# A change to a kernel

A Trainium2 kernel in raw Bass. Each change is traced through the code before it is run; then its result is given, and at the end why.

## The inputs

From the reference program:

~~~python
D_MODEL = 1024
BATCH = 1
SEQ = 256
DEPTH = 2
A_HEADS = 4
A_HEAD_DIM = 128
D_A = A_HEADS * A_HEAD_DIM
CHUNK = 128
B_GROUPS = 4
D_B = D_MODEL - D_A
B_CONV = 3
D_IN_AB = 2 * D_A + 3 * D_B
D_RNN = D_MODEL
LRU_HEADS = 8
LRU_HEAD_DIM = D_RNN // LRU_HEADS
C_CONV = 4
LRU_C = 8.0
N_GROUPS = 4
EXPERTS_PER_GROUP = 8
N_EXPERTS = N_GROUPS * EXPERTS_PER_GROUP
TOP_K = 2
D_EXPERT = 512
MOE_BLOCK = 128
N_EVEN = (DEPTH + 1) // 2
N_ODD = DEPTH // 2
EPS = 1e-6
POOL_WINDOWS = (2, 4, 8, 16)
POOL_GROUPS = len(POOL_WINDOWS)
POOL_GROUP_DIM = D_MODEL // 8
POOL_DIM = POOL_GROUPS * POOL_GROUP_DIM
POOL_WMAX = max(POOL_WINDOWS)
HEAD_DIM = 64
N_Q_HEADS = D_MODEL // 128
N_KV_HEADS = 2
GQA_GROUP = N_Q_HEADS // N_KV_HEADS
ATTN_DIM = N_Q_HEADS * HEAD_DIM
KV_DIM = N_KV_HEADS * HEAD_DIM
WINDOW = 128
BLOCK = 128
ROPE_THETA = 500000.0
ROT_DIM = HEAD_DIM // 4
N_BRANCHES = 2
IN_DIM = POOL_DIM + ATTN_DIM + 2 * KV_DIM + N_BRANCHES * D_MODEL
D_FF = 2816
def setup_inputs(seed=0):
    out = dict(first_inputs(seed))
    for name, value in second_inputs(seed + 1).items():
        if name != "x":
            out[name + "_2"] = value
    return out
def setup_inputs(seed=0):
    import zlib
    import numpy as np
    out = dict(_drawn_inputs(seed))
    spreads = {}
    factors = {'c_b_a': 8.0,
     'c_b_x': 5.849,
     'moe_b_rg': 4.089,
     'q_norm_2': 8.0,
     'k_norm_2': 8.0,
     'sinks_2': 46.118}
    for name, (base, spread) in spreads.items():
        noise = np.random.default_rng([zlib.crc32(name.encode()), seed]).standard_normal(out[name].shape)
        drawn = base * np.exp(spread * noise) if base else spread * noise
        out[name] = __import__('jax').numpy.asarray(drawn.astype(out[name].dtype))
    for name, factor in factors.items():
        out[name] = (out[name] * factor).astype(out[name].dtype)
    return out
~~~

## The kernel

This version passes the check below. Parts that the changes do not touch are left out, as marked.

~~~python
import numpy as np
import concourse.bass as bass
from concourse import mybir
from concourse.alu_op_type import AluOpType as ALU
F32 = mybir.dt.float32
I32 = mybir.dt.int32
BF16 = mybir.dt.bfloat16
F32R = mybir.dt.float32r
ACTF = mybir.ActivationFunctionType
X = mybir.AxisListType.X
P = 128
D = 1024
KD = D // P
T = 256
# ... lines 15 to 18 left out
N_GROUPS, PER_GROUP = 4, 8
N_EXP = N_GROUPS * PER_GROUP
D_EXP = 512
FE = D_EXP // P
CAP = 32
QUAD = P // CAP
QUADS = N_EXP // QUAD
# ... lines 26 to 31 stand in the diff
WINDOWS = (2, 4, 8, 16)
EDGE = max(WINDOWS)
ROT = HD // 4
HALF_ROT = ROT // 2
NEG = -1e30
RING = 6
CHUNK = 256
RING_F = KD * CHUNK
EXP_F = KD * D_EXP
WORK_F = 8912
SCRATCH_F = 10080
def constant_table():
    i = np.arange(P)
    parts = [("ident", np.eye(P)), ("ones", np.ones((P, P))), ("mean", np.full((P, P), 1.0 / D))]
    parts.append(("causal", (i[None, :] <= i[:, None]) * 1.0))
    parts.append(("before", (i[:, None] < i[None, :]) * 1.0))
    parts.append(("eps", np.full((P, 1), EPS)))
    parts.append(("iota", np.tile(np.arange(CAP, dtype=np.float64), (P, 1))))
    parts.append(("rank", np.tile(PER_GROUP - np.arange(PER_GROUP), (P, 1))))
# ... lines 51 to 56 left out
    parts.append(("rcount", np.tile(cnt.reshape(1, -1), (P, 1))))
# ... lines 58 to 64 left out
    return where, np.concatenate([v for _, v in parts], axis=1).astype(np.float32)
def small_layout():
    cols = [("norm_mix_g", 2 * KD), ("norm_ffn_g", 2 * KD), ("norm_final_g", KD),
# ... lines 68 to 73 left out
    for name, n in cols:
        where[name] = (at, n)
        at += n
    return where, at
def dense_chunks():
    def cols(n, l, c0, w=CHUNK):
        return lambda f: of_rows(f(n, l)[:, c0:c0 + w])
    def of_rows(w):
# ... lines 82 to 89 stand in the diff
        return lambda f: f(n, l)[:, c0:c0 + 512].reshape(2, 4, HD, 512).swapaxes(1, 2).reshape(P, -1)
    chunks = []
    chunks += [(("ab", j), wide("ab_w_in", 0, 2 * CHUNK, j), j > 0) for j in range(2)]
    chunks += [(("ab", 2 + j), cols("ab_w_in", 0, c * CHUNK), True) for j, c in enumerate((0, 1, 6, 7, 8, 9, 4, 5))]
    chunks += [(("ab", 10 + c), cols("ab_w_out", 0, c * CHUNK), True) for c in range(4)]
    chunks += [(("lru", c), cols("c_w_in", 0, (4 + c) * CHUNK), c > 0) for c in range(4)]
# ... lines 96 to 109 stand in the diff
            chunks += [((s, 2 + j), cols("w_in_2", l, c * CHUNK), True) for j, c in enumerate([4, 0, 1] + list(range(5, 13)))]
            chunks.append(((s, "pool_w"), heads_of("pool_w_2", l), False))
            chunks += [((s, "wp", c), cols("w_pool_branch_2", l, c * 512, 512), True) for c in range(2)]
            chunks += [((s, "wa", c), attn_rows("w_attn_branch_2", l, c * 512), True) for c in range(2)]
            chunks += [((s, 13 + c), cols("w_out_2", l, c * CHUNK), True) for c in range(4)]
    return chunks
# ... lines 116 to 119 left out
    def up(self, *event):
        self.n += self.step
        self.at[event] = self.n
        return self.sem
# ... lines 124 to 128 left out
    def wait_ge(self, signal, *event):
        value = signal.value(event)
        if self.seen.get(signal.name, 0) < value:
            self.seen[signal.name] = value
            self.e.wait_ge(signal.sem, value)
def build(nc, a, out, known):
    G, V, S, TE = nc.gpsimd, nc.vector, nc.scalar, nc.tensor
    PE, ACT, DVE, POOL, SP = (Waiting(e) for e in (nc.tensor, nc.scalar, nc.vector, nc.gpsimd, nc.sync))
    mm = nc.tensor.matmul
# ... lines 138 to 142 left out
    products = signal("products")
    rounded = signal("rounded")
    acted = signal("acted")
    remainder = signal("remainder")
    vec = signal("vec")
# ... lines 148 to 158 left out
    cw, _ = constant_table()
# ... lines 160 to 163 left out
    def place(name, n, dt=F32, at=None):
        if at is None:
            at = top[0]
            top[0] += (4 * n + 63) // 64 * 64
        return nc.alloc_sbuf_tensor_at(name, [P, n], dt, offset=at)[:, :], at
    def k_view(ap, n):
        return ap.rearrange("p (k n) -> p k n", n=n)
    consts, consts_at = place("consts", n_const)
    small, _ = place("small", n_small)
    xflat, _ = place("xT", KD * T)
    hflat, h_at = place("hT", KD * T)
    xT, hT = k_view(xflat, T), k_view(hflat, T)
    work, work_at = place("work", WORK_F)
    rinv, _ = place("rinv", T + 8)
    root_inverse, rinv, of_token = rinv, rinv[:, 0:T], rinv[:, T:T + TT]
    both = [place(n, KD)[0] for n in ("gain_both", "gain_squared")]
    most_tokens, _ = place("most_tokens", 2, I32)
    zeros, _ = place("zeros", 256, F32)
    zeros = nc.alloc_sbuf_tensor_at("zeros16", [P, 512], BF16, offset=_)[:, :]
    rank_of = nc.alloc_sbuf_tensor_at("rank_of16", [P, 2 * P], BF16, offset=consts_at + 4 * cw["causal"][0])[:, :]
    before16, ones16 = rank_of[:, 0:P], rank_of[:, P:2 * P]
    probe, _ = place("probe", 1)
    n_route = KD * (N_GROUPS + N_EXP)
    routers, _ = place("routers", 2 * n_route)
    w_route = [k_view(routers[:, l * n_route:(l + 1) * n_route], N_GROUPS + N_EXP) for l in range(2)]
    dense, dense_at = place("dense_ring", RING * RING_F)
    dense_ring = [dense[:, s * RING_F:(s + 1) * RING_F] for s in range(RING)]
    ring3, ring3_at = place("expert_ring_a", 3 * EXP_F)
    lent, lent_at = place("expert_ring_b", 3 * EXP_F)
    spare_place, spare_at = place("spare_place", EXP_F)
    assert top[0] <= nc.sbuf_top
    expert_ring = [m[:, s * EXP_F:(s + 1) * EXP_F] for m in (ring3, lent) for s in range(3)]
    extra = [dense[:, s * EXP_F:(s + 1) * EXP_F] for s in range(3)]
    further_places = [work[:, 0:EXP_F], spare_place]
    w_halves = [[place(f"w_{h}{i}", RING_F, F32R, where + 4 * j * RING_F)[0] for j, h in enumerate(("hi", "lo"))]
                for i, where in enumerate((lent_at, lent_at + 8 * RING_F, spare_at))]
# ... lines 200 to 207 stand in the diff
    again_done = {(l, tag): (nc.alloc_semaphore(f"pe_{tag}{l}"), nc.alloc_semaphore(f"act_{tag}{l}"),
                             nc.alloc_semaphore(f"dve_{tag}{l}"),
                             [nc.alloc_semaphore(f"matrix{s}_{tag}{l}") for s in range(RING)],
                             nc.alloc_semaphore(f"shift_{tag}{l}"))
                  for l in range(2) for tag in ("more", "rest")}
    turns = nc.alloc_semaphore("turns")
# ... lines 214 to 237 left out
    silu_g, hidT, hid = ([wk(2 * P) for _ in range(2)] for _ in range(3))
# ... lines 239 to 252 left out
    def rows(m):
        return m.rearrange("p a (r j) -> p (a r) j", j=PER_GROUP)
# ... lines 255 to 263 left out
    hid_f = [work[:, (2 + i) * GF * T:(3 + i) * GF * T] for i in range(2)]
# ... lines 265 to 295 left out
    chunks = dense_chunks()
# ... lines 297 to 300 left out
    halves_of = {key: n % 2 for n, key in enumerate(early)} | {key: n % 3 for n, key in enumerate(halved[len(early):])}
    held_by, held_before = {}, {}
    for key in halved:
# ... lines 304 to 312 left out
        return key[1] in ("d", "wp", "wa") or key[0] in AS_COLUMNS and key[1] in (0, 1)
# ... lines 314 to 322 left out
    STAGES = ["ab", "moe0", "lru", "moe1", "f10", "m0", "f20", "f11", "m1", "f21"]
# ... lines 324 to 326 left out
    before = dict(zip(STAGES, ["in"] + STAGES))
# ... lines 328 to 335 left out
    def after_of(s):
        return STAGES[STAGES.index(s) + 1] if s != STAGES[-1] else None
# ... lines 338 to 349 left out
    def seq(ins, *event):
        ins.then_inc(vec.up(*event), 1)
        DVE.e.wait_ge(vec.sem, vec.n)
        DVE.seen[vec.name] = vec.n
# ... lines 354 to 356 left out
    def pair(ap, q):
        return ap[:, 2 * q:2 * q + 2, :]
    whole_h = view(work, 0, KD)
    def two(b):
        return b.rearrange("p (f t) -> p f t", f=2)
# ... lines 362 to 364 left out
    LAST_PAIR = 2 * QUADS - 1
    FIRST_XS_BANK = (0, 1, 6, 7)
    def places(l):
# ... lines 368 to 379 left out
        last, after = {}, []
# ... lines 381 to 385 left out
    def number_of(pr, s):
        first = (LAST_PAIR - 1) * RING
# ... lines 388 to 391 left out
    def numbered(n):
        first = (LAST_PAIR - 1) * RING
# ... lines 394 to 411 left out
    def pe_program(_):
        emptied = [()] * 8
        def claim(b, *by):
            if emptied[b]:
                PE.wait_ge(*emptied[b])
            emptied[b] = by
# ... lines 418 to 422 left out
        def triple(o, w, x, start, stop, **kw):
            mm(o, w[0], x[0], start=start, stop=False, **kw)
            mm(o, w[0], x[1], start=False, stop=False, **kw)
            return mm(o, w[1], x[0], start=False, stop=stop, **kw)
# ... lines 427 to 440 left out
        def tile_products(key, b, ready, x=h_halves, ks=range(KD), between=None):
            w = weights(key)
            for f in range(2):
                if f and between:
                    between()
                PE.wait_ge(remainder, key, f)
# ... lines 447 to 451 left out
        def rows_in_steps(key, b, ready, steps, x=h_halves, said=None):
# ... lines 453 to 464 left out
        def split_products(key, b, s, between=None):
# ... lines 466 to 477 left out
        def split_by_rows(key, b, s):
# ... lines 479 to 485 left out
            for f in range(2):
                PE.wait_ge(remainder, key, f)
                for k in range(KD):
                    ins = mm(bank[b + f][:, 0:T], w[1][:, f, k, :], h_halves[0][:, k, :], start=False, stop=k == KD - 1,
                             skip_group_check=True)
# ... lines 491 to 513 left out
        def project(s, first, ready, ks=range(KD), x=h_halves, steps=((0, 1, 2, 3, 4, 5), (6, 7))):
            after = after_of(s)
# ... lines 516 to 661 left out
        def moe(l):
# ... lines 663 to 678 left out
            mm(b7[:, 2 * N_EXP:3 * N_EXP], ones16, chosen[:, 1, :], start=False, stop=True).then_inc(
# ... lines 680 to 695 left out
        def gate_up(pr, m, matrix, ks=range(KD)):
# ... lines 697 to 706 left out
        def down(pr, x, f, w, b, cols, parts):
            c = (f % 2) * P + x * 2 * CAP + (f // 2) * CAP
            r0 = (2 * pr + x) * CAP
            w = w.rearrange("p (q f n) -> p q f n", f=FE, n=CHUNK)
            return mm(bank[b][r0:r0 + CAP, cols], hidT[pr][:, c:c + CAP], w[:, parts, f, :], start=f == 0, stop=f == FE - 1)
# ... lines 712 to 726 left out
        def gates_of(l, pair, m):
            matrix = []
            for x in range(2):
                where, event = matrix_event(l, pair, 2 * m + x)
                PE.wait_ge(event, l, pair, 2 * m + x)
# ... lines 732 to 769 left out
        def quad(l, qd):
# ... lines 771 to 781 left out
            for pr in range(2):
# ... lines 783 to 786 left out
                PE.wait_ge(vec, "hid", l, qd, pr)
                claim(4, vec, "hidT", l, qd, pr)
                transposes(4, hid[pr]).then_inc(products.up("hidT", l, qd, pr), 1)
# ... lines 790 to 802 left out
                down_pair(pr, matrix).then_inc(products.up("down", l, 2 * qd + pr), 1)
# ... lines 804 to 813 left out
        def last_downs(l):
            matrix = [matrix_event(l, LAST_PAIR - 1 + pr, 4 + x)[0] for pr in range(2) for x in range(2)]
            for q in range(4):
# ... lines 817 to 822 left out
                ins.then_inc(products.up("down", l, LAST_PAIR, *((q,) if q < 3 else ())), 1)
# ... lines 824 to 838 left out
        def further(l, tag, passes):
            fp, fa, fv, fm, _ = again_done[l, tag]
            with TE.Fori(0, passes) as p:
                with TE.Fori(0, QUADS) as g:
# ... lines 843 to 849 left out
                    for pr in range(2):
# ... lines 851 to 855 left out
                        transposes(4, hid[pr]).then_inc(fp, 1)
# ... lines 857 to 860 left out
                    for q, b in enumerate((5, 0, 1, 4)):
# ... lines 862 to 864 left out
        def ffn(s):
            def gate_up_of(g):
                mean_in = ("g", 1) if s == "f10" else None
                for kind, b in GLU_BANK.items():
                    key = (s, kind[0], g)
                    for f in range(2):
                        claim(b + f, *((acted, "part") if key in AS_LOADED else (vec, "joined")), s, kind, g)
                    if key in AS_LOADED:
                        first_products(s, b)
                    else:
                        if (kind, g) == ("gate", 0):
                            split_by_rows(key, b, s)
                            continue
# ... lines 878 to 908 stand in the diff
                b = 1 + j if j < 3 else 6 + j % 2
                if j < 2:
                    if j == 0:
                        claim(1, acted, "qkv", s, 0)
                        claim(2, acted, "qkv", s, 1)
# ... lines 914 to 916 left out
                elif j == 2:
# ... lines 918 to 953 left out
            PE.wait_ge(remainder, "poolY", s, 3)
# ... lines 955 to 983 left out
            PE.wait_ge(remainder, "oT", s, 1)
# ... lines 985 to 987 left out
        def branch(s, br, i):
# ... lines 989 to 991 left out
            PE.wait_ge(remainder, key, 1)
            w = [k_view(m, 512) for m in w_halves[halves_of[key]]]
            b = BRANCH_BANK[br][i]
            claim(b, vec, "merge", s, br, i)
            for f in range(2):
                for k in range(4):
                    ins = triple(bank[b][:, f * T:(f + 1) * T], [v[:, k, (2 * q + f) * P:(2 * q + f + 1) * P] for v in w],
# ... lines 999 to 1004 left out
                lru()
        for l in range(2):
            ffn(f"f1{l}")
            mix(l)
            ffn(f"f2{l}")
# ... lines 1010 to 1017 stand in the diff
    def act_program(_):
        probes = [0]
        def table(function):
            if probes[0]:
                ACT.wait_ge(acted, "probe", probes[0])
            probes[0] += 1
            S.activation(probe[:, :], zeros[:, 0:2].bitcast(F32), function).then_inc(acted.up("probe", probes[0]), 1)
        def hi(key, halves=(0, 1)):
            ACT.wait_ge(dense_loaded[place_of[key]], *key)
            for f in halves:
                if held_before[key]:
                    ACT.wait_ge(products, *used(held_before[key], f))
                if key[0] in ("lru", "f10"):
                    where = ("b", halves_of[key]) if halves_of[key] < 2 else ("w", 1)
                    ACT.wait_ge(products, *last_of(0 if key[0] == "lru" else 1, *where))
                S.copy(half_of(key, f, 0), tile_of(slot(key), key, f)).then_inc(rounded.up(key, f), 1)
        def square_for_tokens(s, q):
# ... lines 1035 to 1037 left out
            S.activation(pair(squares_of_moe, q), pair(xT, q), ACTF.Square).then_inc(acted.up("sq", s, q), 1)
        def gained(s, q):
            ACT.wait_ge(*x_event(s, q))
            if s == "lru":
                ACT.wait_ge(products, *last_of(0, "b", 2))
            elif s == "f10":
                ACT.wait_ge(products, *last_of(1, "b", 2))
                ACT.wait_ge(vec, "gain_both")
            elif halves_free[s]:
                ACT.wait_ge(products, *halves_free[s])
            for k in (2 * q, 2 * q + 1):
                S.activation(h_halves[0][:, k, :], xT[:, k, :], ACTF.Copy, scale=GAIN[s][:, k:k + 1]).then_inc(
                    rounded.up("h", s, k), 1)
        def whole(s, ks=range(KD)):
            for k in ks:
# ... lines 1053 to 1055 left out
                S.activation(whole_h[:, k, :], xT[:, k, :], ACTF.Copy, scale=GAIN[s][:, k:k + 1]).then_inc(
                    acted.up("whole", s, k), 1)
        def squares(s):
# ... lines 1059 to 1062 left out
            for q in range(4):
                S.activation(pair(hT, q), pair(xT, q), ACTF.Square).then_inc(acted.up("sq", s, q), 1)
# ... lines 1065 to 1068 left out
        def ab():
# ... lines 1070 to 1085 left out
            for j in range(2):
                hi(("ab", 4 + j))
                ACT.wait_ge(vec, "us", j)
                S.activation(pair(ab_y, j), pair(ab_y, j), ACTF.Gelu_apprx_tanh).then_inc(acted.up("u", j), 1)
            ACT.wait_ge(products, "wsT")
            S.copy(wsT.rearrange("p h t -> p (h t)"), bank[2]).then_inc(acted.up("wsT"), 1)
# ... lines 1092 to 1102 left out
            for q in (0, 2, 1, 3):
                ACT.wait_ge(products, ("ab", 9), *(("rows", q) if q < 3 else (1,)))
                ACT.wait_ge(vec, *(("yb", q - 2) if q > 1 else ("ya", 2 * q + 1)))
                S.copy(pair(h_halves[0], q), pair(ab_y, q)).then_inc(rounded.up("y", q), 1)
            hi(("ab", 11))
            project("ab", 10, [("ab", 12), ("ab", 13)])
        def project(s, first, ahead):
            after = after_of(s)
# ... lines 1111 to 1118 left out
        def lru():
# ... lines 1120 to 1134 left out
            def gates(g):
# ... lines 1136 to 1144 left out
                for h in (2 * g, 2 * g + 1):
                    less = lru_cst[:, 1, h:h + 1]
                    ins = S.activation(hT[:, h, :], lru_ra[:, h, :], ACTF.Tanh, bias=less, scale=less)
                ins.then_inc(acted.up("less", g), 1)
                ACT.wait_ge(acted, "less", g)
# ... lines 1150 to 1166 left out
            for g in range(4):
                ACT.wait_ge(vec, "factor", g)
                S.activation(pair(hT, g), pair(hT, g), ACTF.Sqrt).then_inc(acted.up("root", g), 1)
            for j in range(4):
                ACT.wait_ge(vec, "scaled_gate", j)
                S.activation(pair(lru_gate, j), pair(lru_gate, j), ACTF.Gelu_apprx_tanh).then_inc(acted.up("gelu", j), 1)
            hi(("lru", 10))
            hi(("lru", 11))
            for g in range(4):
                ACT.wait_ge(vec, "gy", g)
                ACT.wait_ge(products, ("lru", 7), 1)
                S.copy(pair(h_halves[0], g), pair(lru_gate, g)).then_inc(rounded.up("gy", g), 1)
# ... lines 1179 to 1208 left out
        def quad(l, qd):
            if qd:
                ACT.wait_ge(products, "gather", l, qd, 0)
                ACT.wait_ge(products, "gu", l, 2 * qd - 1, 1)
                S.copy(xs[:, 0:4, :].rearrange("p k c -> p (k c)"), bank[0]).then_inc(acted.up("xs", l, qd), 1)
            else:
                for i, b in enumerate(FIRST_XS_BANK):
                    ACT.wait_ge(products, "gather", l, 0, i)
                    S.copy(xs[:, 2 * i:2 * i + 2, :].rearrange("p k c -> p (k c)"), bank[b][:, 0:2 * P]).then_inc(
# ... lines 1218 to 1221 left out
            S.copy(spread, bank[5][:, 0:T]).then_inc(acted.up("spread", l, qd), 1)
            for pr in range(2):
                ACT.wait_ge(products, "gu", l, 2 * qd + pr, 1)
                if qd:
                    ACT.wait_ge(vec, "hid", l, qd - 1, pr)
# ... lines 1227 to 1229 left out
            if qd == QUADS - 1:
                for q in range(4):
                    ACT.wait_ge(products, "down", l, LAST_PAIR, *((q,) if q < 3 else ()))
                    S.copy(y_slots[:, q * CHUNK:(q + 1) * CHUNK], bank[LAST_Y_BANK[q]][:, 0:CHUNK]).then_inc(
                        acted.up("y", l, qd, q), 1)
                return
            ACT.wait_ge(products, "down", l, 2 * qd + 1)
            S.copy(y_slots[:, 0:512], bank[6]).then_inc(acted.up("y", l, qd), 1)
# ... lines 1238 to 1243 left out
        def further(l, tag, passes):
            fp, fa, fv, _, _ = again_done[l, tag]
            with S.Fori(0, passes) as p:
                with S.Fori(0, QUADS) as g:
                    it = p * QUADS + g
                    S.wait_ge(fp, it * 10 + 1)
                    S.copy(xs[:, 0:4, :].rearrange("p k c -> p (k c)"), bank[0]).then_inc(fa, 1)
                    S.wait_ge(fp, it * 10 + 3)
                    S.copy(spread, bank[5][:, 0:T]).then_inc(fa, 1)
# ... lines 1253 to 1256 left out
                    S.copy(y_slots[:, 0:512], bank[6]).then_inc(fa, 1)
                    S.wait_ge(fv, it * 14 + 14)
        def ffn(s):
            if s == "f10":
                whole(s)
            hi((s, "u", 0))
            if s == "f10":
                for q in range(4):
                    gained(s, q)
                squares(s)
            def part(kind, n):
                b = GLU_BANK[kind]
                ACT.wait_ge(products, (s, kind[0], n), 1)
                if (s, kind, n) == ("f10", "gate", 0):
                    ins = S.copy(silu_f[0], bank[b])
                else:
                    if n > (s == "f10" and kind == "gate"):
                        ACT.wait_ge(vec, "joined", s, kind, n - 1)
                    ins = S.copy(two(part_f[kind]), ps[:, b:b + 2, T:2 * T])
                ins.then_inc(acted.up("part", s, kind, n), 1)
            def silu(n):
                ACT.wait_ge(vec, "gate", s, n)
# ... lines 1279 to 1287 stand in the diff
            hi((s, "u", 1))
            part("up", 0)
# ... lines 1290 to 1317 stand in the diff
            S.activation(mean_of, mean_of, ACTF.Sqrt).then_inc(acted.up("rms_final"), 1)
        def exps(s, blk):
            nm, sk, sm = stat[:, 0:8], stat[:, 16:24], stat[:, 24:32]
            ACT.wait_ge(vec, "max", s, blk)
            for h in range(N_Q):
                S.activation(prob[blk][:, h, :], prob[blk][:, h, :], ACTF.Exp, bias=nm[:, h:h + 1],
# ... lines 1324 to 1340 left out
        def mix(l):
            s = f"m{l}"
            coming = [(s, j) for j in range(2, 13)] + [(s, "wp", 0), (s, "wp", 1)]
            for j in range(13):
                if j == 10:
                    for b in range(2):
# ... lines 1347 to 1350 left out
                        ins.then_inc(rounded.up("poolY", s, b), 1)
# ... lines 1352 to 1382 left out
            for b in (0, 2, 4):
                ACT.wait_ge(products, "pT", s, b)
                S.copy(pT[:, 4 * b * P:4 * (b + 1) * P], bank[PT_BANK[b]]).then_inc(acted.up("pT", s, b), 1)
            hi((s, "wa", 0))
            for q in range(2):
                ACT.wait_ge(products, "oT", s)
                S.copy(oT[0][:, 2 * q:2 * q + 2, :], two(bank[4 + q])).then_inc(rounded.up("oT", s, q), 1)
            hi((s, "wa", 1))
            hi((s, 13))
            for q in range(4):
# ... lines 1393 to 1395 left out
                S.copy(pair(y_halves[0], q), pair(merged, q)).then_inc(rounded.up("merged", s, q), 1)
# ... lines 1397 to 1406 left out
    def dve_program(_):
        def lo(key, halves=(0, 1)):
            for f in halves:
                DVE.wait_ge(rounded, key, f)
                V.tensor_tensor(half_of(key, f, 1), tile_of(slot(key), key, f), half_of(key, f, 0).bitcast(F32),
                                ALU.subtract).then_inc(remainder.up(key, f), 1)
        def lo_pair(event, halves, src, q):
            DVE.wait_ge(rounded, *event)
            V.tensor_tensor(pair(halves[1], q), pair(src, q), pair(halves[0], q).bitcast(F32),
                            ALU.subtract).then_inc(remainder.up(*event), 1)
        def less(s, q):
            for k in (2 * q, 2 * q + 1):
                DVE.wait_ge(rounded, "h", s, k)
                DVE.wait_ge(*x_event(s, q))
                V.scalar_tensor_tensor(h_halves[1][:, k, :], xT[:, k, :], GAIN[s][:, k:k + 1], h_halves[0][:, k, :].bitcast(F32),
                                       ALU.mult, ALU.subtract).then_inc(remainder.up("h", s, k), 1)
# ... lines 1423 to 1435 left out
        def add_to_x(s, q, b, scale):
            if s == "f10":
                DVE.wait_ge(vec, "x_final", 2 * q + 1)
            xs_ = xflat[:, q * 2 * T:(q + 1) * 2 * T]
            V.scalar_tensor_tensor(xs_, bank[b], scale, xs_, ALU.mult, ALU.add).then_inc(vec.up("x", s, q), 1)
        def project(s, first, ahead, scale):
            for j in range(4):
                if j < len(ahead):
                    lo(ahead[j])
                DVE.wait_ge(products, (s, first + j), 1)
# ... lines 1446 to 1448 left out
                else:
                    for k in (2 * j, 2 * j + 1):
                        DVE.wait_ge(vec, "x", s, j)
                        V.tensor_scalar(hT[:, k, :], xT[:, k, :], GAIN[after_of(s)][:, k:k + 1], None, ALU.mult).then_inc(
# ... lines 1453 to 1460 left out
        def ab():
# ... lines 1462 to 1475 left out
            V.tensor_copy(before16, C("before")).then_inc(vec.up("before16"), 1)
            V.tensor_copy(ones16, C("ones")).then_inc(vec.up("ones16"), 1)
            sums, less_mean, std, less_std = (ab_stat[:, i:i + 2] for i in (0, 4, 8, 10))
            for j, b in enumerate((3, 4)):
                DVE.wait_ge(products, ("ab", 2 + j), 1)
                V.tensor_tensor(pair(ab_y, j), two(bank[b]), over_tiles(rinv), ALU.mult).then_inc(vec.up("us", j), 1)
# ... lines 1482 to 1509 left out
            V.tensor_tensor(pair(ab_y, 2), two(bank[3]), pair(ab_acc, 0), ALU.mult).then_inc(vec.up("yb", 0), 1)
# ... lines 1511 to 1526 left out
            V.tensor_tensor(pair(ab_y, 3), two(bank[4]), pair(ab_acc, 1), ALU.mult).then_inc(vec.up("yb", 1), 1)
# ... lines 1528 to 1680 left out
        def weigh(l):
# ... lines 1682 to 1689 left out
            first, second = one1[:, :, of_groups], one2[:, :, of_groups]
# ... lines 1691 to 1722 left out
        def quad(l, qd):
# ... lines 1724 to 1740 left out
            for pr in range(2):
# ... lines 1742 to 1744 left out
                hid_of(pr).then_inc(vec.up("hid", l, qd, pr), 1)
                DVE.wait_ge(products, "hidT", l, qd, pr)
                if qd:
                    DVE.wait_ge(products, "down", l, 2 * (qd - 1) + pr)
                V.tensor_copy(hidT[pr], bank[4][:, 0:2 * P]).then_inc(vec.up("hidT", l, qd, pr), 1)
            if qd < QUADS - 1:
                DVE.wait_ge(products, "down", l, 2 * qd + 1)
# ... lines 1752 to 1771 left out
        def further(l, tag, passes):
            fp, fa, fv, _, shift = again_done[l, tag]
# ... lines 1774 to 1798 left out
        def final_squares():
            DVE.wait_ge(vec, "gain_squared")
            for k in range(KD):
                DVE.wait_ge(acted, "sq", "f10", k // 2)
# ... lines 1803 to 1808 left out
        def mean_final():
            DVE.wait_ge(products, "ms", "f10")
# ... lines 1811 to 1815 left out
        def x_final():
            DVE.wait_ge(acted, "rms", "f10")
            seq(V.reciprocal(rinv_final, root[:, 0:T]))
            for k in range(KD):
                V.scalar_tensor_tensor(xT[:, k, :], xT[:, k, :], FINAL[:, k:k + 1], rinv_final, ALU.mult, ALU.mult).then_inc(
                    vec.up("x_final", k), 1)
        def ffn(s):
            if s == "f10":
                lo((s, "u", 0), (0,))
                for q in range(4):
                    less(s, q)
# ... lines 1827 to 1829 left out
            def joined(kind, n):
                b, to = GLU_BANK[kind], (silu_f if kind == "gate" else hid_f)[n % 2]
                if n >= 2:
                    DVE.wait_ge(vec, "hid", s, n - 2)
                    DVE.wait_ge(rounded, "hid", s, n - 2)
                    DVE.wait_ge(remainder, "hid", s, n - 2)
                DVE.wait_ge(acted, "part", s, kind, n)
                V.tensor_tensor(two(to), ps[:, b:b + 2, 0:T], two(part_f[kind]), ALU.add).then_inc(vec.up("joined", s, kind, n), 1)
            def scaled(kind, n):
                to = (silu_f if kind == "gate" else hid_f)[n % 2]
                DVE.wait_ge(*((acted, "part") if (s, kind, n) == ("f10", "gate", 0) else (vec, "joined")), s, kind, n)
                V.tensor_tensor(two(to), two(to), over_tiles(rinv), ALU.mult).then_inc(vec.up(kind, s, n), 1)
            def hidden(n):
# ... lines 1843 to 1854 stand in the diff
            if s == "f10":
                final_squares()
                joined("up", 0)
                mean_final()
                lo((s, "u", 1), (0,))
# ... lines 1860 to 1862 left out
            else:
                joined("gate", 0)
                lo((s, "u", 1))
                joined("up", 0)
                reciprocal_later(s)
# ... lines 1868 to 1898 stand in the diff
            mf = ms.rearrange("p a u -> p (a u)")
            DVE.wait_ge(acted, "qk_sq", s)
            seq(V.tensor_reduce(mf, sf, X, ALU.add))
            seq(V.tensor_scalar(mf, mf, 1.0 / HD, EPS, ALU.mult, ALU.add), "qk_ms", s)
            yield
# ... lines 1904 to 1959 left out
        def mix(l):
# ... lines 1961 to 1964 left out
            for j in range(13):
# ... lines 1966 to 1973 left out
                elif 3 <= j < 5:
# ... lines 1975 to 1977 left out
                    V.tensor_tensor(uT[:, 2 * (j - 3):2 * (j - 3) + 2, EDGE:], two(bank[b]), over_tiles(rinv), ALU.mult).then_inc(
                        vec.up("u", s, j), 1)
                elif j >= 5:
                    b, c = 6 + j % 2, 2 * (j - 5)
                    DVE.wait_ge(products, (s, j), 1)
                    V.tensor_tensor(sig[:, c:c + 2, :], two(bank[b]), over_tiles(rinv), ALU.mult).then_inc(
# ... lines 1984 to 1994 left out
                elif j == 10:
                    next(own)
                    for g in range(4):
                        DVE.wait_ge(rounded, "poolY", s, g // 2)
                        V.scalar_tensor_tensor(poolY[1][:, g, :], bank[g // 2][:, (g % 2) * T:(g % 2 + 1) * T],
                                               small_of("pool_scale_2", l * 4 + g, 1), poolY[0][:, g, :].bitcast(F32),
                                               ALU.mult, ALU.subtract).then_inc(remainder.up("poolY", s, g), 1)
# ... lines 2002 to 2010 left out
            for q in range(2):
                DVE.wait_ge(rounded, "oT", s, q)
                V.tensor_tensor(oT[1][:, 2 * q:2 * q + 2, :], two(bank[4 + q]), oT[0][:, 2 * q:2 * q + 2, :].bitcast(F32),
                                ALU.subtract).then_inc(remainder.up("oT", s, q), 1)
# ... lines 2015 to 2062 left out
    def sp_program(_):
# ... lines 2064 to 2072 left out
        def dense_load(n):
            key = order[n]
            if n >= RING:
                old = order[n - RING]
                if old in splits:
                    SP.wait_ge(remainder, old, 1)
# ... lines 2079 to 2102 left out
        def piece(l, n, i, parts, said_by=None, last=None):
# ... lines 2104 to 2142 left out
        def further(l, tag, passes):
            fp, fa, fv, fm, _ = again_done[l, tag]
# ... lines 2145 to 2174 left out
        for l in range(2):
            last = order.index(("ab", 13) if l == 0 else ("lru", 11)) + 1
# ... lines 2177 to 2225 left out
def lay_out(inputs):
# ... lines 2227 to 2247 left out
    chunks = dense_chunks()
    dense = np.zeros((len(chunks), P, RING_F), np.float32)
    for i, (_, layout, _) in enumerate(chunks):
# ... lines 2251 to 2256 left out
    for _ in range(2):
# ... lines 2258 to 2270 left out
~~~

## The check

Each version is built for the chip and then run in the instruction-level simulator with its race detector on. The run must end, and the outputs must be finite and agree with the reference within bounds. A version can fail by a data race, a semaphore race, a deadlock, NaN or inf, wrong values, a read of memory that it has not written, or a refusal by the build. The simulator fills memory that was never written with NaN and refuses most reads of bytes that still belong to an earlier tile.

## Change 1, to the kernel above

~~~diff
--- before.py
+++ after.py
@@ -26,6 +26,9 @@
 D_FF = 2816
 GF = 2
 N_GRP = D_FF // P // GF
+N_F = D_FF // P
+E_ROWS = -(-N_F // KD)
+LAST_OF_FFN = [("e", 0), ("e", 1), ("d", N_GRP // 2), ("e", 2), ("e", 3), ("e", 4), ("e", 5)]
 HD = 64
 N_Q, N_KV = 8, 2
 N_HEADS = N_Q + N_KV
@@ -82,8 +85,11 @@
         return w.reshape(-1, P, w.shape[1]).swapaxes(0, 1).reshape(P, -1)
     def wide(n, l, c0, half):
         return lambda f: of_rows(f(n, l)[half * D // 2:(half + 1) * D // 2, c0:c0 + 2 * CHUNK])
-    def rows(n, l, g):
-        return lambda f: of_rows(f(n, l)[g * GF * P:(g + 1) * GF * P])
+    def first_columns(n, l, j):
+        return lambda f: of_rows(f(n, l)[j * D // 2:(j + 1) * D // 2, 0:D // 2])
+    def last_columns(n, l, i):
+        c, r = divmod(i, E_ROWS)
+        return lambda f: of_rows(f(n, l)[r * D:(r + 1) * D, D // 2 + c * CHUNK:D // 2 + (c + 1) * CHUNK])
     def heads_of(n, l):
         return lambda f: f(n, l).swapaxes(0, 1).reshape(P, -1)
     def attn_rows(n, l, c0):
@@ -96,14 +102,18 @@
     chunks += [(("lru", n), heads_of(n, 0), False) for n in ("c_w_a", "c_w_x")]
     chunks += [(("lru", 4 + c), cols("c_w_in", 0, c * CHUNK), True) for c in range(4)]
     chunks += [(("lru", 8 + c), cols("c_w_out", 0, c * CHUNK), c >= 2) for c in range(4)]
-    ffn_order = [("g", 0), ("u", 0), ("g", 1), ("u", 1)]
+    ffn_order = []
     for n in range(N_GRP):
-        ffn_order += [("d", n)] + ([("g", n + 2), ("u", n + 2)] if n + 2 < N_GRP else [])
+        ffn_order += [("g", n), ("u", n)] + ([("d", n // 2 - 1)] if n and n % 2 == 0 else [])
+    ffn_order += LAST_OF_FFN
     for l in range(2):
         for s, w in ((f"f1{l}", "w_ffn1"), (f"m{l}", None), (f"f2{l}", "w_ffn2")):
             if w:
                 for kind, g in ffn_order:
-                    piece = rows(w + "_down_2", l, g) if kind == "d" else cols(w + "_gu_2", l, g * CHUNK + (D_FF if kind == "u" else 0))
+                    if kind in "de":
+                        chunks.append(((s, kind, g), (first_columns, last_columns)[kind == "e"](w + "_down_2", l, g), True))
+                        continue
+                    piece = cols(w + "_gu_2", l, g * CHUNK + (D_FF if kind == "u" else 0))
                     chunks.append(((s, kind, g), piece, (s, kind, g) != ("f10", "g", 0)))
                 continue
             chunks += [((s, j), wide("w_in_2", l, 2 * CHUNK, j), True) for j in range(2)]
@@ -200,8 +210,8 @@
     h_both, _ = place("h_both", 2 * KD * T, F32R, lent_at + 16 * RING_F)
     h_pairs = k_view(h_both, 2 * T)
     h_halves = [h_pairs[:, :, j * T:(j + 1) * T] for j in range(2)]
-    hid_halves = [[place(f"hid_{h}{i}", GF * T, F32R, ring3_at + 4 * (2 * i + j) * GF * T)[0]
-                   for j, h in enumerate(("hi", "lo"))] for i in range(2)]
+    hid_both, _ = place("hid_both", N_F * 2 * T, F32R, ring3_at)
+    hid_pairs = k_view(hid_both, 2 * T)
     scratch, _ = place("scratch", SCRATCH_F, F32, ring3_at + 16 * GF * T)
     ps = nc.alloc_psum_tensor("ps", [P, 8, 512], F32)
     bank = [ps[:, b, :] for b in range(8)]
@@ -878,31 +888,50 @@
                         split_products(key, b, s, (lambda: square_mean(s, 7)) if key[1:] == mean_in else None)
                 if g == 0 and not mean_in:
                     square_mean(s, 7)
-            def down(g):
-                key, x = (s, "d", g), hid_halves[g % 2]
+            def first_columns(j):
+                key = (s, "d", j)
+                w = [k_view(m, D // 2) for m in w_halves[halves_of[key]]]
+                if j == 0:
+                    for dt in range(4):
+                        claim(4 + dt, vec, "x", s, dt // 2)
+                for h in range(2 if 4 * j + 4 <= N_F else 1):
+                    fs = (2 * h, 2 * h + 1)
+                    PE.wait_ge(remainder, "hid", s, 2 * j + h)
+                    PE.wait_ge(rounded, key, h)
+                    for dt in range(4):
+                        for f in fs:
+                            mm(bank[4 + dt], w[0][:, f, dt * P:(dt + 1) * P], hid_pairs[:, 4 * j + f, :], start=j == f == 0,
+                               stop=False, skip_group_check=True)
+                    PE.wait_ge(remainder, key, h)
+                    for dt in range(4):
+                        for f in fs:
+                            ins = mm(bank[4 + dt][:, 0:T], w[1][:, f, dt * P:(dt + 1) * P], hid_pairs[:, 4 * j + f, 0:T],
+                                     start=False, stop=False, skip_group_check=True)
+                    ins.then_inc(products.up(key, h if 4 * j + 4 <= N_F else 1), 1)
+            def last_columns(i):
+                key = (s, "e", i)
                 w = weights(key)
-                PE.wait_ge(remainder, "hid", s, g)
-                last = g == N_GRP - 1
-                steps = [(f, k) for f in range(GF) for k in range(KD)]
-                if last:
-                    steps = [(f, k) for q in range(4) for f in range(GF) for k in (2 * q, 2 * q + 1)]
-                    PE.wait_ge(remainder, key, 1)
-                for n, (f, k) in enumerate(steps):
+                c, r = divmod(i, E_ROWS)
+                ks = range(min(KD, N_F - r * KD))
+                for f in range(2):
+                    if r == 0:
+                        claim(2 * c + f, vec, "x", s, 2 + c)
+                    PE.wait_ge(rounded, key, f)
+                    for k in ks:
+                        PE.wait_ge(remainder, "hid", s, (r * KD + k) // GF)
+                        mm(bank[2 * c + f], w[0][:, f, k, :], hid_pairs[:, r * KD + k, :], start=r == k == 0, stop=False,
+                           skip_group_check=True)
                     PE.wait_ge(remainder, key, f)
-                    ins = triple(bank[4 + k // 2][:, (k % 2) * T:(k % 2 + 1) * T], [v[:, f, k, :] for v in w],
-                                 [h[:, f * T:(f + 1) * T] for h in x], g == f == k % 2 == 0, False, skip_group_check=True)
-                    if last and n % 4 == 3:
-                        ins.then_inc(products.up(key, "q", n // 4), 1)
-                    elif not last and k == KD - 1:
-                        ins.then_inc(products.up(key, f), 1)
-            gate_up_of(0)
-            for g in range(1, N_GRP):
+                    for k in ks:
+                        ins = mm(bank[2 * c + f][:, 0:T], w[1][:, f, k, :], hid_pairs[:, r * KD + k, 0:T], start=False, stop=False,
+                                 skip_group_check=True)
+                    ins.then_inc(products.up(key, f), 1)
+            for g in range(N_GRP):
                 gate_up_of(g)
-                if g == 1:
-                    for q in range(4):
-                        claim(4 + q, vec, "x", s, q)
-                down(g - 1)
-            down(N_GRP - 1)
+                if g and g % 2 == 0:
+                    first_columns(g // 2 - 1)
+            for kind, i in LAST_OF_FFN:
+                (first_columns if kind == "d" else last_columns)(i)
         def mix(l):
             s = f"m{l}"
             for j in range(13):
@@ -1010,8 +1039,8 @@
     def used(key, f):
         if by_rows(key) and key[1] in (0, 1) or key[0][0] == "m" and key[1] == 2:
             return key, 1
-        if key[1] == "d" and key[2] == N_GRP - 1:
-            return key, "q", 3
+        if key[1:] == ("d", N_GRP // 2):
+            return key, 1
         if key[1] in ("wp", "wa"):
             return "branch", key[0], int(key[1] == "wa"), 2 * key[2] + 1
         return key, f
@@ -1279,9 +1308,7 @@
                 S.activation(silu_f[n % 2], silu_f[n % 2], ACTF.Silu).then_inc(acted.up("silu", s, n), 1)
             def hid_hi(n):
                 ACT.wait_ge(vec, "hid", s, n)
-                if n >= 2:
-                    ACT.wait_ge(products, (s, "d", n - 2), 1)
-                S.copy(hid_halves[n % 2][0], hid_f[n % 2]).then_inc(rounded.up("hid", s, n), 1)
+                S.copy(hid_pairs[:, 2 * n:2 * n + 2, 0:T], two(hid_f[n % 2])).then_inc(rounded.up("hid", s, n), 1)
             last = N_GRP - 1
             hi((s, "g", 1))
             part("gate", 0)
@@ -1290,28 +1317,37 @@
             if s == "f10":
                 rms_final()
             rms_later(s, 7)
-            hi((s, "d", 0))
             silu(0)
             hid_hi(0)
             for n in range(1, N_GRP):
-                if n > 1:
-                    hi((s, "d", n - 1))
                 part("gate", n)
-                hi((s, "d", n) if n == last else (s, "g", n + 1))
+                hi((s, "d", n // 2 - 1) if n % 2 == 0 else (s, "g", n + 1))
                 silu(n)
                 part("up", n)
-                if n < last:
+                if n % 2:
                     hi((s, "u", n + 1))
+                elif n < last:
+                    hi((s, "g", n + 1))
+                else:
+                    hi((s, "e", 0))
                 hid_hi(n)
-            if s != "f21":
-                after = STAGES[STAGES.index(s) + 1]
-                if after[0] == "m":
-                    hi((after, 0))
-                    hi((after, 1))
-                else:
-                    hi((after, "g", 0))
-                for q in range(4):
-                    gained(after, q)
+                if n % 2 == 0:
+                    hi((s, "u", n + 1) if n < last else (s, "e", 1))
+            after = after_of(s)
+            hi((s, "d", N_GRP // 2))
+            hi((s, "e", 2))
+            if after:
+                gained(after, 0)
+                gained(after, 1)
+            hi((s, "e", 3))
+            hi((s, "e", 4))
+            if after:
+                gained(after, 2)
+            hi((s, "e", 5))
+            if after:
+                for key in [(after, 0), (after, 1)] if after[0] == "m" else [(after, "g", 0)]:
+                    hi(key)
+                gained(after, 3)
                 squares(after)
         def rms_final():
             ACT.wait_ge(vec, "mean_of")
@@ -1843,12 +1879,11 @@
                 DVE.wait_ge(acted, "silu", s, n)
                 DVE.wait_ge(vec, "up", s, n)
                 V.tensor_tensor(hid_f[n % 2], silu_f[n % 2], hid_f[n % 2], ALU.mult).then_inc(vec.up("hid", s, n), 1)
-                if n == 0:
-                    lo((s, "d", 0), (0,))
                 DVE.wait_ge(rounded, "hid", s, n)
                 DVE.wait_ge(vec, "hid", s, n)
-                V.tensor_tensor(hid_halves[n % 2][1], hid_f[n % 2], hid_halves[n % 2][0].bitcast(F32),
-                                ALU.subtract).then_inc(remainder.up("hid", s, n), 1)
+                V.tensor_tensor(hid_pairs[:, 2 * n:2 * n + 2, T:2 * T], two(hid_f[n % 2]),
+                                hid_pairs[:, 2 * n:2 * n + 2, 0:T].bitcast(F32), ALU.subtract).then_inc(
+                                    remainder.up("hid", s, n), 1)
             last = N_GRP - 1
             sum_squares(s)
             lo((s, "g", 1))
@@ -1868,31 +1903,58 @@
                 scaled("gate", 0)
             scaled("up", 0)
             hidden(0)
-            lo((s, "d", 0), (1,))
             for n in range(1, N_GRP):
-                if n > 1:
-                    lo((s, "d", n - 1))
                 joined("gate", n)
                 scaled("gate", n)
-                lo((s, "d", n) if n == last else (s, "g", n + 1))
+                lo((s, "d", n // 2 - 1) if n % 2 == 0 else (s, "g", n + 1))
                 joined("up", n)
                 scaled("up", n)
-                if n < last:
+                if n % 2:
                     lo((s, "u", n + 1))
+                elif n < last:
+                    lo((s, "g", n + 1))
+                else:
+                    lo((s, "e", 0))
                 hidden(n)
+                if n % 2 == 0:
+                    lo((s, "u", n + 1) if n < last else (s, "e", 1))
                 if s == "f10" and n == 1:
                     x_final()
-            key = (s, "d", last)
-            if s != "f21":
-                after = STAGES[STAGES.index(s) + 1]
+            after = after_of(s)
+            lo((s, "d", N_GRP // 2))
+            lo((s, "e", 2))
+            for q in range(2):
+                DVE.wait_ge(products, (s, "d", N_GRP // 2), 1)
+                add_both(s, q)
+                if after:
+                    less(after, q)
+            lo((s, "e", 3))
+            lo((s, "e", 4))
+            DVE.wait_ge(products, (s, "e", 2), 1)
+            add_both(s, 2)
+            if after:
+                less(after, 2)
+            lo((s, "e", 5))
+            if after:
                 lo((after, 0) if after[0] == "m" else (after, "g", 0))
-            for q in range(4):
-                DVE.wait_ge(products, key, "q", q)
-                add_to_x(s, q, 4 + q, 0.5)
-                if s != "f21" and q:
-                    less(after, q - 1)
-            if s != "f21":
+            for f in range(2):
+                DVE.wait_ge(products, (s, "e", 5), f)
+                add_tile(s, f)
+            if after:
                 less(after, 3)
+        def add_both(s, q):
+            if s == "f10":
+                DVE.wait_ge(vec, "x_final", 2 * q + 1)
+            b, x = (4, 6, 0)[q], pair(xT, q)
+            seq(V.scalar_tensor_tensor(x, ps[:, b:b + 2, 0:T], 0.5, x, ALU.mult, ALU.add))
+            V.scalar_tensor_tensor(x, ps[:, b:b + 2, T:2 * T], 0.5, x, ALU.mult, ALU.add).then_inc(vec.up("x", s, q), 1)
+        def add_tile(s, f):
+            if s == "f10":
+                DVE.wait_ge(vec, "x_final", 6 + f)
+            x = xT[:, 6 + f, :]
+            seq(V.scalar_tensor_tensor(x, bank[2 + f][:, 0:T], 0.5, x, ALU.mult, ALU.add))
+            ins = V.scalar_tensor_tensor(x, bank[2 + f][:, T:2 * T], 0.5, x, ALU.mult, ALU.add)
+            ins.then_inc(vec.up("x", s, *((3,) if f else (3, "first"))), 1)
         def head_norm(s):
             l = int(s[1])
             qf, sf = qk.rearrange("p a u c -> p (a u) c"), sq.rearrange("p a u c -> p (a u) c")
~~~

### Trace

1. The hunks in order.
- Constants: N_GRP = 2816/128/2 = 11, N_F = 22, E_ROWS = 3. LAST_OF_FFN is e0, e1, d5, e2, e3, e4, e5.
- Layouts: `rows` is replaced by `first_columns` (512 rows × columns 0:512) and `last_columns` (1024 rows × 256 columns).
- Chunk order: d(n/2-1) follows g, u of each even n, then the tail.
- SBUF: `hid_halves` (8192 bytes at ring3_at) becomes `hid_both`, F32R, 22×512 elements.
- PE: `down` becomes `first_columns` (banks 4-7) and `last_columns` (banks 0-3).
- `used`: d5 maps to `(key, 1)`.
- ACT: `hid_hi` writes `hid_pairs` and loses its products wait; the order of `hi` and `gained` changes.
- DVE: the order of `lo` changes, the hid remainder goes to columns T:2T, and `add_both` and `add_tile` are added.

2. Chunk sizes. RING_F = 2048. d0..d4 give 4×512 = 2048. d5 has rows 2560:2816, so 2×512 = 1024. e2 and e5 have rows 2048:2816, so 6×256 = 1536. Are short pieces accepted? The host array is `np.zeros((len(chunks), P, RING_F))`; the copy lines are left out. Short pieces already occur: `c_w_a` holds 8 heads of 128×128, which is 1024 per partition. The padding is zero, and PE reads only f 0,1 of d5 and k 0..5 of e2 and e5.

3. Halves. `by_rows` is true for key[1] == "d", so its halves are contiguous 1024-element blocks. Half h of a d chunk is therefore row tiles 2h and 2h+1 of width 512, and `fs = (2 * h, 2 * h + 1)` with `PE.wait_ge(rounded, key, h)` agrees. An e chunk is column-tiled like gate chunks and is read as `w[0][:, f, k, :]`. It takes the gate layout through the same `weights`.

4. Arithmetic. `hid_pairs[:, i, :]` is [hi | lo], 512 wide. w_hi times it fills one 2 KiB bank, and w_lo times hi adds to columns 0:T. The two column halves are then added to x at 0.5 each, so all three products are present. d0 starts at f=0 per bank and e0/e3 start at k=0 per bank; everything else has start=False. No second group shares a bank, so no start clears a neighbour's bits. The d5 inputs are tiles 20, 21 = hid 10. e2 covers tiles 16..21, and its last wait is hid 21//2 = 10. Columns 0:512 are x tiles 0..3 (banks 4-7); c=0 is tiles 4,5 (banks 0,1); c=1 is tiles 6,7 (banks 2,3). `b = (4, 6, 0)[q]` and `bank[2 + f]` match these.

5. Chunk order against ACT order. ACT: g1, u1, g2, u2, then at n=2 d0, g3, u3; n=3 g4, u4; n=4 d1, g5, u5; n=10 d4, e0, e1; then d5, e2, e3, e4, e5. This is the chunk order. DVE's `lo` sequence is the same.

6. Does the three-place rotation block? At n=2, hi(d0) needs u1 consumed, hi(g3) needs g2 and hi(u3) needs u2, each already required by a `part`. At n=3, hi(g4) needs d0. PE runs d0 before g3 and needs only hid 0 and 1. At n=10, hi(e0) needs g10 and hi(e1) needs u10, while hi(d5) needs d4, whose inputs are hid 8 and 9. hi(e2) needs e0, and e0 needs bank 0 released by joined gate 10. All of these are reachable.

7. Tail across engines. DVE reaches add_both(0) after lo(e2), and ACT issues hi(e2) before gained(0). DVE less(0) waits for gained(0), which waits for x 0, already raised. hi(e3) needs e1 and hi(e4) needs d5. x 2 needs e2. hi(e5) needs e2. The next stage's first key needs e3 and its second needs e4; neither e3 nor e4 waits for x 3. add_tile needs e5, whose lo precedes it. No cycle appears.

8. Does reuse of a weight place see the right event? d0..d4 raise (key,0) and (key,1). d5 has one trip because 24 <= 22 is false, and it raises (key,1). `used` returns that event for both halves. e chunks raise (key,f). `dense_load` waits remainder(old,1), which each new lo raises, d5 included.

9. PSUM release. Banks 4..7 are claimed at d0; x 0 covers 4,5 and x 1 covers 6,7. Bank 7 earlier held the square mean and is waited for by `claim`. Banks 0..3 pass from joined to x 2 and x 3. Event ("x", s, 3) is raised only by f=1, after both tiles. DVE reads 4-7 while PE writes 0-3, and bank 2 while PE writes 3, so the same bank is never shared. The Trainium skill's PSUM page puts the collision per bank and quadrant, so different banks are clean.

10. Same-engine hazards on DVE. The second add reads x written by the first; `seq` puts an increment and a wait between them. The Trainium skill's VectorE page requires such a wait for a same-engine read-after-write. Each add has one PSUM tensor input, which is legal.

11. Memory. hid_both is 22×512×4 = 45056 bytes inside ring3's 49152. Scratch begins at ring3_at + 8192 and ends at 48512, so bytes 8192..45056 now overlap. Who else touches them during an FFN? `hid_f` is in `work`. The placement of `part_f` and the mixer buffers is left out.

12. Can a later stage overwrite hid too early? DVE leaves the FFN after waiting (s,"e",5),1, the last product. ACT leaves after gained(after,3), which needs x 3 and so the same product. For the reverse direction, hid_hi(0) needs vec hid 0, which needs that stage's g0 and u0, issued after every earlier PE read. The Trainium skill's TensorE page says matmuls complete in program order. Dropping the (d, n-2) wait is closed because each n has its own slot.

13. f10's final norm. x_final runs after hidden(1) and before hidden(2). hid 2 is the first write past byte 8192 and waits vec hid 2, so even temporaries in scratch would be finished. x_final also precedes every add to x.

14. Operands. `two(hid_f)` and `hid_pairs[:, 2n:2n+2, 0:T]` are both [P,2,256]. The hi half is written in F32R by ACT and bitcast for DVE as in `less`. Moving width 512 is the allowed maximum.

15. Weighing. Layout, sums, event names, bank releases and three-place progress all close. The riskiest access is hid_both across scratch. It closes on `DVE.wait_ge(products, (s, "e", 5), f)` for later stages, leaving only unseen placements (`part_f`, or mixer contents kept across FFNs). The forecast is a pass.

Verdict before the run: it passes the check (chance of passing: 77 in 100).

### Result

The version failed with a data race.

~~~text
RaceCondition: Single-core race (core 0)
WRITE(w_hi1_69) without proper synchronization with prior op READ(w_hi1_69) which is DVE instruction #1416, but this WRITE is only synchronized with DVE instructions through #1415.
Prior Instruction I-18413 : DVE TensorTensor wait:S[rounded]>=522 out=[dt.float32r@w_lo1_70_set+1024:[[2048, 128], [1, 1024]]] in=[dt.float32@dense_ring_63_set+11264:[[12288, 128], [1, 1024]], dt.float32@w_hi1_69_set+1024:[[2048, 128], [1, 1024]]] op=AluOpType.subtract  update:S[remainder]++1
Current Instruction I-15113 : ACT TensorCopy out=[dt.float32r@w_hi1_69_set+1024:[[2048, 128], [1, 1024]]] in=[dt.float32@dense_ring_63_set+4224:[[12288, 128], [256, 8], [1, 128]]]  update:S[rounded]++1
~~~

## Trying a fix

DVE #1416 (I-18413) subtracts half 1 of a row-split chunk: dense_ring offset 11264 is slot 5 plus 1024. The ACT copy I-15113 reads 4224, slot 2 plus 128, so it is `f` = 1 of a column chunk. Those fit d5 and, three chunks later, e4 in the same place. `hi` and `lo` still convert both halves of d5, but `first_columns` makes one trip, waits only `PE.wait_ge(remainder, key, h)` with `h` = 0 (#1415), then raises `(key, 1)`. The changed `used` gives that event to `hi` of e4, so the padding's read at `w_hi1` is not covered. The event must follow remainder `(key, 1)`. Waiting there keeps the event that `dense_load` needs, which skipping the padding half would lose. e2 and e5 wait for both halves.

~~~diff
--- before.py
+++ after.py
@@ -903,5 +903,5 @@
                             mm(bank[4 + dt], w[0][:, f, dt * P:(dt + 1) * P], hid_pairs[:, 4 * j + f, :], start=j == f == 0,
                                stop=False, skip_group_check=True)
-                    PE.wait_ge(remainder, key, h)
+                    PE.wait_ge(remainder, key, h if 4 * j + 4 <= N_F else 1)
                     for dt in range(4):
                         for f in fs:
~~~

The d5 product now follows both DVE subtractions, so ACT's wait before e4 covers #1416 too. No cycle is added: `lo` of d5 converts both halves before `add_both`, and its half 1 needs only `hi` of d5, which waits for d4. Counts and space stay unchanged. The remaining risk is a second fault hidden behind this race, most likely where `hid_both` overlaps scratch or at a bank handover in left-out lines. A pass is more likely than not. Chance of passing: 77 in 100.

The patched version passed the check.

The run confirms that the race is gone and that no other fault showed under this check; the patched version was not run on a chip. The patch cures the fault for the check with one real wait. PE's d5 products with the low half now also wait for the padding's subtraction. The printed lines show no other place to mend. The try also rests on left-out lines: the slot order, `half_of` and the filling of `held_before` are not printed, so that e4 takes the place of d5 is read from the offsets in the message and from the printed `n % 3` rotation.

## Why change 1 failed

The rule is the message's: a write must be ordered after an earlier read of the same bytes. A release event from PE proves only PE's own earlier work and what was ordered before it by the waits that PE had passed. Before the change `down` waited for the remainder of both halves of each chunk, so its products covered both subtractions.

The stage is likely f21. Elsewhere `gained(after, 0)` waits for x 0, which DVE raises after `lo` of d5; in f21 `if after:` skips it. The definition of `x_event` is left out, so the wait for x 0 is read from its use.

By the code, a chip's values would not suffer from this pair: PE never uses half 1 of d5, and e4's own `lo` rewrites w_lo later.

On a chip. Only the checker objects to this; by the code and the pages no harm to the result on a chip follows (not run).

The trace in hindsight. Step 8 draws a false conclusion from true statements. It says that d5 "has one trip because 24 <= 22 is false, and it raises (key,1)", and that `used` returns that event for both halves. It assumed that an event named 1 covers half 1, and did not ask which remainder stood before the increment. Setting `PE.wait_ge(remainder, key, h)` beside `def lo(key, halves=(0, 1))` would have shown the uncovered read. The patched version changes that wait alone.

Step 7 recorded that hi(e4) needs d5, but used it only to look for a cycle.

Step 12 is false for the last stage: "ACT leaves after gained(after,3)" cannot hold in f21, where `after` is None. Tracing the tail for f21 by itself would have shown the x 0 wait absent and the d5 product as the only printed order. Step 15 counted the event names as closed, which fails at d5, and put the risk on hid_both instead.

To carry over. When an event tells a writer that a place is free, check that every other engine's accesses to the whole place are ordered before the write, by that event or by another wait. A part that the signalling engine skips, such as the padding of a short chunk, is easy to miss. Check it also in the stages where optional waits are absent.
